# A change to a kernel

A Trainium2 kernel in Tile. Each change is traced through the code before it is run; then its result is given, and at the end why.

## The inputs

From the reference program:

~~~python
D_MODEL = 1024
BATCH = 1
SEQ = 512
DEPTH = 2
CTX_LEN = 256
GRID_W = 64
RWKV_HEADS = 4
RWKV_HEAD = 64
RWKV_DIM = RWKV_HEADS * RWKV_HEAD
DECAY_LORA = 64
AAA_LORA = 64
MV_LORA = 32
GATE_LORA = 128
LNX_EPS = 64e-5
ATT_HEADS = 8
ATT_KV_HEADS = 2
ATT_GROUP = ATT_HEADS // ATT_KV_HEADS
ATT_HEAD = 64
ATT_Q_DIM = ATT_HEADS * ATT_HEAD
ATT_KV_DIM = ATT_KV_HEADS * ATT_HEAD
ATT_SCALE = ATT_HEAD ** -0.5
WINDOW = 128
BLOCK = 128
ROPE_BASE = 10000.0
ROPE_FREQS = ATT_HEAD // 4
NEG_INF = -1e30
FOURIER_GROUPS = 4
FOURIER_GROUP_DIM = 64
FOURIER_DIM = FOURIER_GROUPS * FOURIER_GROUP_DIM
N_BRANCH = 3
D_FF = 2816
EPS = 1e-6
RWKV_COL_SIZES = (RWKV_DIM, RWKV_DIM, RWKV_DIM, DECAY_LORA, DECAY_LORA, AAA_LORA, AAA_LORA, GATE_LORA)
RWKV_COLS = sum(RWKV_COL_SIZES)
IN_SIZES = (RWKV_COLS, ATT_Q_DIM, ATT_KV_DIM, ATT_KV_DIM, FOURIER_DIM, N_BRANCH * D_MODEL)
IN_COLS = sum(IN_SIZES)
kernel_name = "hybrid_rwkv7_swa_fourier_diffusion_block"
~~~

The reference program's inputs, by name, type and shape:

~~~text
x: float32 [1, 512, 1024]
c: float32 [1, 1024]
ctx: float32 [1, 256, 1024]
c_ctx: float32 [1024]
mod_w: float32 [2, 1024, 6144]
mod_b: float32 [2, 6144]
norm_mix_pre: float32 [2, 1024]
norm_mix_post: float32 [2, 1024]
norm_ffn_pre: float32 [2, 1024]
norm_ffn_post: float32 [2, 1024]
w_in: float32 [2, 1024, 5248]
rwkv_mu: float32 [2, 2, 1152]
rwkv_w0: float32 [2, 2, 256]
rwkv_w2: float32 [2, 2, 64, 256]
rwkv_a0: float32 [2, 2, 256]
rwkv_a2: float32 [2, 2, 64, 256]
rwkv_g2: float32 [2, 128, 256]
rwkv_k_k: float32 [2, 256]
rwkv_k_a: float32 [2, 256]
rwkv_r_k: float32 [2, 256]
rwkv_lnx_w: float32 [2, 256]
rwkv_lnx_b: float32 [2, 256]
rwkv_v0: float32 [1, 256]
rwkv_v1: float32 [1, 256, 32]
rwkv_v2: float32 [1, 32, 256]
attn_sink: float32 [2, 8]
w_branch_rwkv: float32 [2, 256, 1024]
w_branch_attn: float32 [2, 512, 1024]
w_branch_fourier: float32 [2, 256, 1024]
w_out: float32 [2, 1024, 1024]
ffn_up: float32 [2, 1024, 5632]
ffn_conv_w: float32 [2, 3, 2816]
ffn_conv_b: float32 [2, 2816]
ffn_down: float32 [2, 2816, 1024]
~~~

## The kernel

This version passes the check below. Parts that the changes do not touch are left out, as marked.

~~~python
import math
from contextlib import ExitStack
import concourse.bass as bass
import concourse.tile as tile
from concourse import mybir
F32 = mybir.dt.float32
F32R = mybir.dt.float32r
BF16 = mybir.dt.bfloat16
AF = mybir.ActivationFunctionType
ALU = mybir.AluOpType
AX = mybir.AxisListType
PSUM = bass.MemoryType.PSUM
D = 1024
TL = 512
TC = 256
TT = TL + TC
DEPTH = 2
KD = D // 128
RH = 4
RWKV_DIM = 256
NRW = 9
LORA = 64
MV = 32
DFF = 2816
NF = DFF // 128
ATT_SCALE = 0.125
EPS = 1e-6
LNX_EPS = 64e-5
CH = 64
NEG = -1e30
QC = 1152
KC = QC + 512
VC = KC + 128
FC = VC + 128
GC = FC + 256
DECAY = math.exp(-0.5)
# ... lines 37 to 40 left out
class Kern:
    def __init__(self, tc, I, C, out, dbg=None):
        self.tc = tc
        self.nc = tc.nc
        self.I = I
        self.C = C
        self.out = out
        self.dbg = dbg or {}
        self.n = 0
    def pool(self, name, bufs=1, side="left", space=None):
        kw = dict(name=name, bufs=bufs)
        if space is not None:
            return self.tc.alloc_tile_pool(space=space, **kw)
        return self.tc.alloc_tile_pool(side=side, reuse_waits="tile", **kw)
    def t(self, pool, shape, tag, dt=F32, bufs=None):
        self.n += 1
        kw = {} if bufs is None else {"bufs": bufs}
        return pool.tile(list(shape), dt, tag=tag, name=f"{tag}_{self.n}", **kw)
    def ps(self, tag="x"):
        self.n += 1
        for p, bufs in reversed(self.psums):
            if tag in bufs:
                return p.tile([128, 1024 if tag == "s" else 512], F32, tag=tag, name=f"{tag}_{self.n}", bufs=bufs[tag])
        raise KeyError(tag)
    def banks(self, *cuts):
        for p, _ in reversed(self.psums):
            p.release()
        self.psums = []
        for c in cuts:
            self.bank_push(**c)
    def bank_push(self, **bufs):
        self.n += 1
        p = self.tc.alloc_tile_pool(name=f"psp{self.n}", bufs=1, space=PSUM, reuse_waits="tile")
        self.psums.append((p, bufs))
    def bank_pop(self):
        self.psums.pop()[0].release()
    def act(self, out, in_, func=AF.Copy, **kw):
        return self.nc.scalar.activation(out, in_, func, **kw)
    def dump(self, key, ap):
        if key in self.dbg:
            self.nc.sync.dma_start(out=self.dbg[key], in_=ap)
    def split(self, pool, full, tag_hi, tag_lo, n, hi_eng="act", lo_eng="pool", bufs=None):
        hi = self.t(pool, [128, n], tag_hi, F32R, bufs)
        lo = self.t(pool, [128, n], tag_lo, F32R, bufs)
        self.hilo(hi, lo, full, hi_eng, lo_eng)
        return hi, lo
    def hilo(self, hi, lo, full, hi_eng="act", lo_eng="pool"):
        nc = self.nc
        if hi_eng == "act":
            self.act(hi, full)
        elif hi_eng == "dve":
            nc.vector.tensor_copy(hi, full)
        else:
            nc.gpsimd.tensor_copy(hi, full)
        e = nc.gpsimd if lo_eng == "pool" else nc.vector
        e.tensor_tensor(lo, full, hi.bitcast(F32), ALU.subtract)
    def wload(self, src, nk=8, lo_engs=("pool",)):
# ... lines 98 to 102 left out
        while k < nk:
            n = min(4, nk - k)
            raw = self.t(self.ring, [128, 4, 128], "wr", bufs=3)
            nc.sync.dma_start(out=raw[:, :n], in_=view[:, k:k + n])
            hi = self.t(self.ring, [128, 4, 128], "wh", F32R)
            lo = self.t(self.ring, [128, 4, 128], "wl", F32R)
            self.hilo(hi[:, :n], lo[:, :n], raw[:, :n], "act", lo_engs[i % len(lo_engs)])
            out += [(hi[:, j], lo[:, j]) for j in range(n)]
# ... lines 111 to 113 left out
    def gemm3(self, ps, lhs, rhs, first=True, last=True):
        nk = len(lhs)
        for k in range(nk):
            (lh, ll), (rh, rl) = lhs[k], rhs[k]
            mm = self.nc.tensor.matmul
            mm(ps, lhsT=lh, rhs=rh, start=first and k == 0, stop=False)
            mm(ps, lhsT=lh, rhs=rl, start=False, stop=False)
            mm(ps, lhsT=ll, rhs=rh, start=False, stop=last and k == nk - 1)
    def setup(self):
# ... lines 123 to 135 left out
        self.mT = [self.t(cp, [128, 48, 2], f"mT_{l}") for l in range(DEPTH)]
        self.sT = self.t(cp, [128, KD, 32], "sT")
        self.mrow = [tc.dram_tile([4, 2, 2048], F32, name=f"mrow{l}") for l in range(DEPTH)]
        self.hd = [tc.dram_tile([TT, D], F32, name=f"hd{i}") for i in range(2 * DEPTH)]
        self.vfd = tc.dram_tile([128, 2, TT], F32, name="vfd")
        self.zd = [tc.dram_tile([8, 128, TT], F32, name=f"zd{l}") for l in range(DEPTH)]
        self.atd = [tc.dram_tile([128, KD, 2, TT], F32, name=f"atd{l}") for l in range(DEPTH)]
    def cond(self):
        nc = self.nc
        p = self.pool("condp", side="right")
        rows = self.t(p, [16, 128], "rows")
        nc.sync.dma_start(out=rows[0:8], in_=self.I["c"].rearrange("o (k p) -> (o k) p", p=128))
        nc.sync.dma_start(out=rows[8:16], in_=self.I["c_ctx"].rearrange("(k p) -> k p", p=128))
        ps = self.ps()
        nc.tensor.transpose(ps[:, :16], rows, self.ident[0:16, 0:16])
        nc.vector.memset(self.sT, 0.0)
        self.act(self.sT[:, :, 0:2].rearrange("p k s -> p s k"), ps[:, :16].rearrange("p (s k) -> p s k", k=8), AF.Silu)
        p.release()
    def vectors(self, l):
        nc, I = self.nc, self.I
# ... lines 156 to 158 left out
        def ld(dst, row, ap):
            n = ap.shape[0]
            nc.sync.dma_start(out=dst[row:row + n], in_=ap)
            return row + n
# ... lines 163 to 183 left out
    def mods(self, which, pool, tag="x", bufs=3):
        nc = self.nc
        for l, r in which:
            ps = self.ps(tag)
            for k in range(KD):
                for g in range(2):
                    mw = self.t(pool, [128, 1024], "mw", bufs=bufs)
                    c0 = r * 2048 + g * 1024
                    nc.sync.dma_start(out=mw, in_=self.I["mod_w"][l, k * 128:(k + 1) * 128, c0:c0 + 1024])
                    for c in (2 * g, 2 * g + 1):
                        nc.tensor.matmul(ps[32 * c:32 * c + 32, :], lhsT=self.sT[:, k, :],
                                         rhs=mw[:, (c - 2 * g) * 512:(c - 2 * g + 1) * 512], start=(k == 0),
                                         stop=(k == KD - 1), tile_position=(0, 32 * c))
                    yield
            msb = self.t(pool, [128, 512], "msb", bufs=1)
# ... lines 199 to 212 left out
    def advance(self, bg, n):
        for _ in range(n):
            if bg is None or next(bg, self) is self:
                return
    def gains(self, l, which):
        v = 1 if which == "mix" else 4
        row = V_NMIX if which == "mix" else V_NFFN
        G = self.t(self.cp, [128, KD, 2], f"G{l}{which}")
        self.nc.vector.scalar_tensor_tensor(
            G, self.mT[l][:, 8 * v:8 * v + 8], 1.0,
            self.V1[l][:, row:row + 8].unsqueeze(2).broadcast_to((128, KD, 2)), ALU.add, ALU.mult)
        return G, self.mT[l][:, 8 * (v - 1):8 * (v - 1) + 8]
    def rstd(self, pool, ss, n, scale, eps):
        nc = self.nc
        a = self.t(pool, [128, 8], "rs_a", bufs=2)
        r = self.t(pool, [128, 8], "rs_r", bufs=2)
        nc.gpsimd.tensor_scalar(a[:, :n], ss, scale, eps, ALU.mult, ALU.add)
        nc.gpsimd.tensor_tensor(r[:, :n], a[:, :n], self.mhalf[:, :n], ALU.pow)
        return r
    def prenorm(self, G, sh, hs, pool, atp, ntok=6):
        nc = self.nc
        xs = []
        for i in range(ntok):
# ... lines 236 to 240 left out
            nc.vector.tensor_scalar(x, hs[i], r[:, 0:1], None, ALU.mult)
            xs.append(x)
        at = []
        for k in range(KD):
            hi = self.t(atp, [128, TT], "at", F32R)
            lo = self.t(atp, [128, TT], "at", F32R)
            for s, (t0, n) in enumerate(((0, 4), (4, 2))):
                if t0 >= ntok:
# ... lines 249 to 258 left out
                e.tensor_tensor(lo[:, c0:c0 + w], full[:, :w], hi[:, c0:c0 + w].bitcast(F32), ALU.subtract)
            at.append((hi, lo))
        return at
    def proj(self, W, at, lat=True, ctx=True):
        pl = pc = None
        if lat:
            pl = self.ps("mm")
            self.gemm3(pl[:, :TL], W, [(h[:, :TL], l[:, :TL]) for h, l in at])
        if ctx:
            pc = self.ps("mm")
            self.gemm3(pc[:, :TC], W, [(h[:, TL:TT], l[:, TL:TT]) for h, l in at])
        return pl, pc
    def postnorm(self, l, r, mixes, hsrc, hdst, pool, ntok=6):
# ... lines 272 to 274 left out
        MG = []
# ... lines 276 to 280 left out
        for s in range(2 if ntok > 4 else 1):
# ... lines 282 to 284 left out
            nc.gpsimd.tensor_tensor(m, m, gp, ALU.mult)
            MG.append(m)
        hs = []
        for i in range(ntok):
# ... lines 289 to 296 left out
            nc.sync.dma_start(out=hdst(i), in_=mixes[i])
            hs.append(mixes[i])
        return hs
    def ffn(self, l, at, accp, pool, ctx=True, bg=None):
        nc = self.nc
        V2 = self.V2[l]
# ... lines 303 to 309 left out
        for f in range(NF):
            Wg = self.wload(up[:, f * 128:(f + 1) * 128])
            pg = self.proj(Wg, at, ctx=ctx)
            Wv = self.wload(up[:, DFF + f * 128:DFF + (f + 1) * 128])
            pv = self.proj(Wv, at, ctx=ctx)
            z = self.t(pool, [128, TT], "z", bufs=2)
            g = self.t(pool, [128, TT], "g", bufs=2)
# ... lines 317 to 327 left out
            self.hilo(hi[:, :n], lo[:, :n], g[:, :n], "act", "dve")
            hid.append((hi, lo))
            raw = self.t(pool, [128, D], "dr", bufs=2)
            nc.sync.dma_start(out=raw, in_=down[f * 128:(f + 1) * 128, :])
            dh = self.t(pool, [128, D], "dh", F32R, bufs=3)
            dl = self.t(pool, [128, D], "dl", F32R, bufs=3)
            self.hilo(dh, dl, raw, "act", "pool")
            dw.append((dh, dl))
            self.advance(bg, 3)
            if f % 2 == 1:
# ... lines 338 to 364 left out
    def rwkv_params(self, l, pool):
        nc, I = self.nc, self.I
# ... lines 367 to 372 left out
        V = self.V1[l]
# ... lines 374 to 386 left out
    def shift(self, l, c, pl, pc, dst, x):
        nc = self.nc
        V = self.V1[l]
        c0 = x[:, 14 + c:15 + c]
        m0 = V[:, V_MU0 + c:V_MU0 + c + 1]
        m1 = V[:, V_MU1 + c:V_MU1 + c + 1]
        for p, o, n in ((pl, 0, TL), (pc, TL, TC)):
            d = dst[:, o:o + n]
            self.act(d, p[:, :n], AF.Identity, scale=c0)
            nc.vector.scalar_tensor_tensor(d[:, 1:], p[:, :n - 1], m0, d[:, 1:], ALU.mult, ALU.add)
            nc.vector.scalar_tensor_tensor(d[:, :n - 1], p[:, 1:n], m1, d[:, :n - 1], ALU.mult, ALU.add)
    def sig(self, e, sign=1.0, eng=None):
        (eng or self.nc.vector).tensor_scalar(e, e, 0.5 * sign, 0.5 * sign, ALU.mult, ALU.add)
    def rwkv_tokens(self, l, F, P, pool, tmp):
        nc = self.nc
        x = P["x"]
        V = self.V1[l]
# ... lines 404 to 409 left out
        else:
            v1 = self.t(tmp, [128, 2, MV], "v1")
            nc.sync.dma_start(out=v1, in_=self.I["rwkv_v1"][l - 1].rearrange("(k p) c -> p k c", p=128))
            v2 = self.t(tmp, [MV, RWKV_DIM], "v2")
            nc.sync.dma_start(out=v2, in_=self.I["rwkv_v2"][l - 1])
            vf = self.t(tmp, [128, 2, TT], "vf", bufs=1)
            nc.sync.dma_start(out=vf, in_=self.vfd)
            vl = self.t(tmp, [MV, TT], "vl", bufs=1)
            for o, n in halves:
                ps = self.ps()
# ... lines 420 to 423 left out
            for k in range(2):
                for o, n in halves:
                    ps = self.ps()
                    nc.tensor.matmul(ps[:, :n], lhsT=v2[:, k * 128:(k + 1) * 128], rhs=vl[:, o:o + n], start=True,
                                     stop=True)
                    s = self.t(tmp, [128, TL], "vs", bufs=2)
                    self.act(s[:, :n], ps[:, :n], AF.Tanh, scale=0.5, bias=x[:, 23 + k:24 + k])
                    self.sig(s[:, :n])
# ... lines 432 to 434 left out
        for k in range(2):
            q = self.t(tmp, [128, TT], "kq", bufs=1)
            self.act(q, F["k"][:, k], AF.Square, scale=V[:, V_KK + k:V_KK + k + 1])
            for o, n in halves:
# ... lines 439 to 447 left out
    def wkv_features(self, l, w, F, P, wp, wt):
        nc = self.nc
        x = P["x"]
        NC = 2
        WT = NC * CH
        W = {}
        MR = self.t(wp, [128, 4 * NC, 128], "MR", bufs=2)
# ... lines 455 to 459 left out
        def rows(t, h):
            return t[64 * h:64 * h + 64]
        for d in range(2):
            lo = base + los[d]
            def flip(s):
                return s[:, :, ::-1] if d else s
            def tok(t):
                return flip(t[:, :, lo:lo + WT])
            pp = self.ps()
            for z, (lw, xx) in enumerate(((P["w2"], F["xw"]), (P["a2"], F["xa"]))):
                for k in range(2):
                    c = (2 * z + k) * WT
                    nc.tensor.matmul(pp[:, c:c + WT], lhsT=lw[64 * d:64 * d + 64, k * 128:(k + 1) * 128],
                                     rhs=xx[64 * d:64 * d + 64, lo:lo + WT], start=True, stop=True)
            sw = self.t(wt, [128, 2, WT], "wt")
            ta = self.t(wt, [128, 2, WT], "wt")
            for z, (o, b, sc) in enumerate(((sw, 2 * d, 0.5), (ta, 4 + 2 * d, -0.5))):
                for k in range(2):
# ... lines 478 to 481 left out
            L = self.t(wt, [128, 2, WT], "wt")
            nc.vector.tensor_tensor_scan(L.rearrange("p k t -> p (k t)"), self.smask, sw.rearrange("p k t -> p (k t)"),
                                         0.0, ALU.mult, ALU.add)
            kf = self.t(wt, [128, 2, WT], "wt")
            for k in range(2):
                self.act(kf[:, k], ta[:, k], AF.Identity, scale=x[:, 8 + k:9 + k], bias=x[:, 10 + k:11 + k])
            e1 = self.t(wp, [128, 2, NC, CH + 1], "e1", bufs=4)
            nc.gpsimd.memset(e1[:, :, :, 0:1], 1.0)
            self.act(e1[:, :, :, 1:], L.rearrange("p k (c t) -> p k c t", t=CH), AF.Exp, scale=-DECAY)
            e2 = self.t(wt, [128, 2, WT], "wt")
            self.act(e2, L, AF.Exp, scale=DECAY, bias=x[:, 25:26])
            nc.gpsimd.tensor_tensor(kf, kf, tok(F["k"]), ALU.mult)
# ... lines 494 to 502 left out
            BK = self.t(wp, [128, NC, 2, 128], "BK", bufs=4)
# ... lines 504 to 531 left out
    def wkv_scan(self, l, win, F, S, wb):
        nc = self.nc
        w, W, MR, los = win
        NC = 2
        TTt = self.wkv_inverse(MR, wb)
        cur = self.wkv_prep(0, S, W, wb)
        for h in range(2):
            z0 = cur[0][h][64 * h:64 * h + 64]
            if S["Z"] is None:
                nc.gpsimd.memset(z0, 0.0)
            else:
                nc.gpsimd.tensor_copy(z0, S["Z"][64 * h:64 * h + 64])
        for j in range(NC):
            nxt = self.wkv_prep(j + 1, S, W, wb) if j + 1 < NC else None
            self.wkv_step(l, w, j, F, S, W, MR, TTt, cur, nxt, wb, los)
            cur = nxt
    def wkv_inverse(self, MR, wp):
        nc = self.nc
        mm = nc.tensor.matmul
        NI = 8
        Fm = self.t(wp, [128, 16, 32], "iv", bufs=3)
        F16 = self.t(wp, [128, 16, 16], "F16", bufs=1)
        T = self.t(wp, [128, 16, 16], "T16", bufs=1)
        tmp = self.t(wp, [128, 64], "itmp", bufs=1)
        m0, m1, r1 = (self.lmask[:, z:z + 1] for z in (0, 1, 2))
        nc.vector.transpose(Fm.rearrange("l t s -> l (t s)"), MR[:, :, 0:64].rearrange("q i (b t) -> q t b i", b=4))
# ... lines 558 to 560 left out
        for q in range(15):
            n, m = 15 - q, q + 1
            t_ = tmp[:, 0:n * m].rearrange("p (a b) -> p a b", b=m)
            nc.vector.tensor_tensor(t_, F16[:, m:16, q:m].broadcast_to((128, n, m)), T[:, q:m, 0:m].broadcast_to((128, n, m)),
                                    ALU.mult)
# ... lines 566 to 623 left out
    def wkv_prep(self, j, S, W, wp):
# ... lines 625 to 631 left out
        ZV = [self.t(wp, [128, 4, 64], f"ZV{h}", bufs=2) for h in range(2)]
        XV = [self.t(wp, [128, 4, 64], f"XV{h}", bufs=2) for h in range(2)]
# ... lines 634 to 640 left out
        BT = self.t(wp, [128, 4, 128], "BT", bufs=2)
        self.act(BT, pb.rearrange("p (u t) -> p u t", u=4))
        return ZV, XV, BT
    def wkv_step(self, l, w, j, F, S, W, MR, TTt, cur, nxt, wp, los):
# ... lines 645 to 649 left out
        ZV, XV, BT = cur
# ... lines 651 to 707 left out
    def rwkv_readout(self, l, F, P, pool, tmp):
        nc = self.nc
        V = self.V1[l]
        x = P["x"]
        halves = ((0, TL), (TL, TC)) if l == 0 else ((0, TL),)
        parts = (("l", 0, TL), ("c", TL, TC))[:len(halves)]
        n = TT if l == 0 else TL
        dv = self.t(tmp, [128, 2, TT], "dv", bufs=1)
        va = self.t(tmp, [128, 2, TT], "va", bufs=1)
        out = [self.t(pool, [128, TT], "slab") for k in range(2)]
        def head_sum(src, use):
            for z, (o, w) in enumerate(halves):
                ps = self.ps()
                nc.tensor.matmul(ps[:, :w], lhsT=self.onesbd, rhs=src[z] if isinstance(src, list) else src[:, o:o + w],
                                 start=True, stop=True)
                use(ps[:, :w], slice(o, o + w), z)
        for k in range(2):
            y = [F["y" + q][:, k] for q, _, _ in parts]
            head_sum(y, lambda ps, c, z: nc.vector.scalar_tensor_tensor(dv[:, k, c], ps, -1.0 / 64, y[z], ALU.mult, ALU.add))
            sq = self.t(tmp, [128, TT], "sq", bufs=2)
            self.act(sq[:, :n], dv[:, k, :n], AF.Square)
            head_sum(sq, lambda ps, c, z: self.act(va[:, k, c], ps, AF.Ln, scale=1.0 / 64, bias=self.lneps))
        self.act(va[:, :, :n], va[:, :, :n], AF.Exp, scale=-0.5)
        for k in range(2):
            nc.vector.scalar_tensor_tensor(dv[:, k, :n], dv[:, k, :n], V[:, V_LW + k:V_LW + k + 1], va[:, k, :n], ALU.mult,
                                           ALU.mult)
            rk = self.t(tmp, [128, TT], "sq", bufs=2)
            for q, o, w in parts:
                nc.vector.scalar_tensor_tensor(rk[:, o:o + w], F["r"][:, k, o:o + w], x[:, 12 + k:13 + k], F["kb" + q][:, k],
                                               ALU.mult, ALU.mult)
            bo = self.t(tmp, [128, TT], "bo", bufs=1)
            head_sum(rk, lambda ps, c, z: nc.vector.tensor_tensor(bo[:, c], ps, F["v"][:, k, c], ALU.mult))
            nc.vector.scalar_tensor_tensor(dv[:, k, :n], dv[:, k, :n], V[:, V_LB + k:V_LB + k + 1], bo[:, :n], ALU.add,
                                           ALU.add)
            for o, w in halves:
                ps = self.ps()
                nc.tensor.matmul(ps[:, :w], lhsT=P["g2"][:, k * 128:(k + 1) * 128], rhs=F["xg"][:, o:o + w], start=True,
                                 stop=True)
                nc.vector.tensor_tensor(out[k][:, o:o + w], ps[:, :w], dv[:, k, o:o + w], ALU.mult)
        return out
    def att_consts(self):
        nc, cp, C = self.nc, self.cp, self.C
        self.rot = self.t(cp, [128, 128], "rot")
        nc.sync.dma_start(out=self.rot, in_=C["c_rot"])
        self.identb = self.t(cp, [128, 128], "identb", BF16)
        nc.vector.tensor_copy(self.identb, self.ident)
        self.mprev = self.t(cp, [128, 128], "mprev", BF16)
        nc.gpsimd.memset(self.mprev, 0.0)
        nc.gpsimd.affine_select(out=self.mprev, in_=self.mprev, pattern=[[1, 128]], compare_op=ALU.is_ge, fill=NEG, base=0,
                                channel_multiplier=-1)
        self.mnext = self.t(cp, [128, 128], "mnext", BF16)
        nc.gpsimd.memset(self.mnext, 0.0)
        nc.gpsimd.affine_select(out=self.mnext, in_=self.mnext, pattern=[[-1, 128]], compare_op=ALU.is_ge, fill=NEG, base=0,
                                channel_multiplier=1)
        self.ones = self.t(cp, [128, 128], "ones")
        nc.gpsimd.memset(self.ones, 1.0)
        self.sink = [self.t(cp, [128, 8], f"sink{l}") for l in range(DEPTH)]
        for l in range(DEPTH):
            nc.gpsimd.memset(self.sink[l], 0.0)
            for o in (0, 64):
                nc.sync.dma_start(out=self.sink[l][o:o + 1], in_=self.I["attn_sink"][l:l + 1, :])
    def rope(self, t, cos, sin, tmp):
        nc = self.nc
        ps = self.ps("a")
        nc.tensor.matmul(ps, lhsT=self.rot, rhs=t[:, :TL], start=True, stop=True)
        r = self.t(tmp, [128, TL], "rope", bufs=1)
        nc.vector.tensor_tensor(r, ps, sin, ALU.mult)
        nc.gpsimd.tensor_tensor(t[:, :TL], t[:, :TL], cos, ALU.mult)
        nc.vector.tensor_tensor(t[:, :TL], t[:, :TL], r, ALU.add)
    def kv_layout(self, k, v, pool):
        nc = self.nc
        ks = self.t(pool, [128, TT], "slab")
        nc.sync.dma_start(out=ks[0:64], in_=k[64:128])
        nc.sync.dma_start(out=ks[64:128], in_=k[0:64])
        vt = self.t(pool, [128, TT], "slab").rearrange("p (i t) -> p i t", t=128)
        for c, n in ((0, 4), (4, 2)):
            ps = self.ps("a")
            for i in range(n):
                nc.tensor.transpose(ps[:, i * 128:(i + 1) * 128], v[:, (c + i) * 128:(c + i + 1) * 128], self.ident)
            self.act(vt[:, c:c + n], ps[:, :n * 128].rearrange("p (i t) -> p i t", t=128))
        return ks, vt
    def attend(self, l, units, q, k, ks, vt, slab, pool):
        work = [(t, i0, n, i) for t, i0, n in units for i in range(i0, i0 + n)]
        ya = {}
        po = None
        prev = None
        for t, i0, n, i in work:
            cur = (t, i0, n, i, self.scores(l, t, i, q, k, ks, pool))
            if prev is not None:
                po = self.values(prev, po, vt, ya, slab, pool)
            prev = cur
        self.values(prev, po, vt, ya, slab, pool)
        return [ya[t] for t in sorted(ya)]
    def scores(self, l, t, i, q, k, ks, pool):
        nc = self.nc
        g = t // 2
        keys = [(4, 2)]
        if i < 4:
            a, b = max(0, i - 1), min(4, i + 2)
            n0 = min(2, b - a)
            keys.append((a, n0))
            if b - a > n0:
                keys.append((a + n0, b - a - n0))
        w = 128 * sum(n for _, n in keys)
        ss = [self.ps("s") for _ in range(2)]
        for hh in range(2):
            o = 64 * hh
            qq = q[t][o:o + 64, i * 128:(i + 1) * 128]
            kt = k if g == hh else ks
            ps = ss[hh]
            c = 0
            for a, n in keys:
                masked = [z for z in range(n) if a + z < 4 and abs(a + z - i) == 1]
                nc.tensor.matmul(ps[:, c:c + n * 128], lhsT=qq, rhs=kt[o:o + 64, a * 128:(a + n) * 128], start=True,
                                 stop=not masked)
                for z in masked:
                    nc.tensor.matmul(ps[:, c + z * 128:c + (z + 1) * 128], lhsT=self.identb,
                                     rhs=self.mprev if a + z < i else self.mnext, start=False, stop=z == masked[-1])
                c += n * 128
            nc.tensor.matmul(ps[:, w:w + 1], lhsT=self.ones[o:o + 64], rhs=self.sink[l][o:o + 64, 2 * t + hh:2 * t + hh + 1],
                             start=True, stop=True)
        out = []
        for hh in range(2):
            ps = ss[hh]
            st = self.t(pool, [128, 4], "st", bufs=6)
            P = self.t(pool, [128, 648], "P", bufs=6)
            nc.vector.tensor_scalar(P[:, :w + 1], ps[:, :w + 1], -1.0, None, ALU.mult, ALU.min, accum_out=st[:, 0:1])
            self.act(P[:, :w + 1], P[:, :w + 1], AF.Exp, scale=-1.0, bias=st[:, 0:1], accum_out=st[:, 1:2])
            nc.vector.reciprocal(st[:, 2:3], st[:, 1:2])
            if hh:
                self.act(P[:, :w], P[:, :w], AF.Copy, scale=st[:, 2:3])
            else:
                nc.vector.tensor_scalar(P[:, :w], P[:, :w], st[:, 2:3], None, ALU.mult)
            out.append(P)
        return [blk for a, n in keys for blk in range(a, a + n)], out
    def values(self, item, po, vt, ya, slab, pool):
        nc = self.nc
        t, i0, n, i, (blks, PP) = item
        g = t // 2
        nk = len(blks)
        w = nk * 128
        if i == i0:
            po = self.ps("a")
        pts = []
        for hh, P in enumerate(PP):
            ps = self.ps("s")
            for z in range(nk):
                c = slice(z * 128, (z + 1) * 128)
                nc.tensor.transpose(ps[:, c], P[:, c], self.ident)
            PT = self.t(pool, [128, 640], "PT", bufs=3)
            if hh:
                nc.vector.tensor_copy(PT[:, :w], ps[:, :w])
            else:
                self.act(PT[:, :w], ps[:, :w])
            pts.append(PT)
        c = (i - i0) * 128
        for z in range(nk):
            for hh in range(2):
                nc.tensor.matmul(po[64 * hh:64 * hh + 64, c:c + 128], lhsT=vt[:, blks[z], g * 64:(g + 1) * 64],
                                 rhs=pts[hh][:, z * 128:(z + 1) * 128], start=z == 0, stop=z == nk - 1,
                                 tile_position=(0, 64 * hh))
        if i == i0 + n - 1:
            if t not in ya:
                ya[t] = self.t(slab, [128, TT], "slab")
            self.act(ya[t][:, i0 * 128:(i0 + n) * 128], po[:, :n * 128])
        return po
    def fourier(self, z, ctx, pool, tmp):
        nc, C = self.nc, self.C
        ntok = 6 if ctx else 4
        dd = self.t(tmp, [128, 256], "dd", bufs=1)
        nc.sync.dma_start(out=dd, in_=C["c_dd"])
        pc = self.t(tmp, [128, 6, 2, 256], "pc", bufs=1)
        for i in range(ntok):
            ps = self.ps("a")
            for k in range(2):
                nc.tensor.matmul(ps[:, k * 256:(k + 1) * 256], lhsT=z[k][:, i * 128:(i + 1) * 128], rhs=dd, start=True,
                                 stop=True)
            self.act(pc[:, i], ps.rearrange("p (k c) -> p k c", k=2))
        y = [self.t(pool, [128, TT], "slab") for _ in range(2)]
        for name, t0, n in (("c_dft", 0, 4), ("c_dftc", 4, 2)):
            if t0 >= ntok:
                continue
            w = n * 128
            pp = self.ps("s")
            ps = [pp[:, 0:512], pp[:, 512:1024]]
            for i in range(n):
                tb = self.t(tmp, [128, 2, 512], "tb", bufs=1)
                nc.sync.dma_start(out=tb[:, :, :w], in_=C[name][i])
                for k in range(2):
                    for s in range(2):
                        nc.tensor.matmul(ps[k][:, :w], lhsT=pc[:, t0 + i, k, s * 128:(s + 1) * 128], rhs=tb[:, s, :w],
                                         start=i == 0 and s == 0, stop=i == n - 1 and s == 1)
            for k in range(2):
                self.act(y[k][:, t0 * 128:t0 * 128 + w], ps[k][:, :w])
        return y
    def mix(self, l, at, hp, A, B, release):
        nc, tc, I = self.nc, self.tc, self.I
        ctx = l == 0
        n = TT if ctx else TL
        w_in = I["w_in"][l]
        colw = lambda c: self.wload(w_in[:, c:c + 128])
        atp = at["pool"]
        at = at["tiles"]
        for k in range(KD):
            for s in range(2):
                nc.sync.dma_start(out=self.atd[l][:, k, s], in_=at[k][s].bitcast(F32))
        rp = self.pool("rp", side=B)
        P = self.rwkv_params(l, rp)
        F = {m: self.t(rp, [128, 2, TT], m) for m in ("r", "k", "v")}
        F.update({m: self.t(rp, [128, TT], m) for m in ("xw", "xa", "xg")})
        dst = [F[m][:, k] for m in ("r", "k", "v") for k in range(2)] + [F["xw"], F["xa"], F["xg"]]
        for c in (6, 7, 8, 2, 3, 4, 5, 0, 1):
            pl, pc = self.proj(colw(c * 128), at)
            self.shift(l, c, pl, pc, dst[c], P["x"])
        tmp = self.pool("rtmp", side=B)
        self.rwkv_tokens(l, F, P, rp, tmp)
        tmp.release()
        wa = self.pool("wa", side=B)
        wt = self.pool("wt", bufs=6, side=B)
        wb = self.pool("wb", side=B)
        S = {"Z": None}
        if ctx:
            F["yc"] = self.t(wb, [128, 2, TC], "yc", bufs=1)
            F["kbc"] = self.t(wb, [128, 2, TC], "kbc", bufs=1)
        with tc.high_priority():
            w0 = self.wkv_features(l, 0, F, P, wa, wt)
            w1 = self.wkv_features(l, 1, F, P, wa, wt)
            self.wkv_scan(l, w0, F, S, wb)
        stg = self.pool("stg", bufs=2, side=B)
        for j, (c, wide) in enumerate([(KC, 1), (VC, 1), (FC, ctx), (FC + 128, ctx)] + [(QC + 128 * j, ctx) for j in range(4)]):
            t = self.t(stg, [128, TT], "stg")
            pl, pc = self.proj(colw(c), at, ctx=wide)
            sc = {} if j < 4 else dict(scale=ATT_SCALE)
            self.act(t[:, :TL], pl, **sc)
            if wide:
                self.act(t[:, TL:], pc[:, :TC], **sc)
            m = TT if wide else TL
            nc.sync.dma_start(out=self.zd[l][j, :, :m], in_=t[:, :m])
        atp.release()
        self.ring.release()
        stg.release()
        self.bank_pop()
        self.bank_push(s=2, a=1)
        slab = self.pool("slab", bufs=11, side=A)
        yl = self.pool("yl", side=A)
        F["yl"] = self.t(yl, [128, 2, TL], "yl")
        F["kbl"] = self.t(yl, [128, 2, TL], "kbl")
        with tc.high_priority():
            for w in range(2, 7):
                w0, w1 = w1, self.wkv_features(l, w, F, P, wa, wt) if w < 6 else None
                self.wkv_scan(l, w0, F, S, wb)
        def back(j, wide=True):
            t = self.t(slab, [128, TT], "slab")
            m = TT if wide else TL
            nc.sync.dma_start(out=t[:, :m], in_=self.zd[l][j, :, :m])
            return t
        z = [back(2 + j, ctx) for j in range(2)]
        k_ = back(0)
        v_ = back(1)
        q = [back(4 + j, ctx) for j in range(4)]
        fp = self.pool("fp", side=A)
        yf = self.fourier(z, ctx, slab, fp)
        fp.release()
        ap = self.pool("rope", side=A)
        cos = self.t(ap, [128, TL], "cos")
        nc.sync.dma_start(out=cos, in_=self.C["c_cos"])
        sin = self.t(ap, [128, TL], "sin")
        nc.sync.dma_start(out=sin, in_=self.C["c_sin"])
        self.rope(k_, cos, sin, ap)
        for t in q:
            self.rope(t, cos, sin, ap)
        ks, vt = self.kv_layout(k_, v_, slab)
        ap.release()
        ap = self.pool("ap", side=A)
        groups = ((0, 4), (4, 2))[:2 if ctx else 1]
        ya = self.attend(l, [(t, i0, n) for t in range(4) for i0, n in groups], q, k_, ks, vt, slab, ap)
        ap.release()
        tmp = self.pool("rtmp", side=A)
        yr = self.rwkv_readout(l, F, P, slab, tmp)
        tmp.release()
        yl.release()
        wb.release()
        wt.release()
        wa.release()
        rp.release()
        self.banks(dict(mm=6, x=2))
        self.ring = self.pool("ring", bufs=4, side=A)
        at2 = self.pool("at2", bufs=2 * KD, side=A)
        at = []
        for k in range(KD):
            pr = []
            for s in range(2):
                t = self.t(at2, [128, TT], "at", F32R)
                nc.gpsimd.dma_start(out=t[:, :n], in_=self.atd[l][:, k, s, :n])
                pr.append(t)
            at.append(pr)
        mg = self.pool("mg", bufs=KD, side=B)
        yh = self.pool("yh", bufs=16, side=B)
        gp = self.pool("gp", side=B)
        bg = None
        if l == 0:
            mp = self.pool("modp", side=B)
            bg = self.mods(((0, 1), (0, 2)), mp)
        ys = []
        for t in yr + ya + yf:
            hi = self.t(yh, [128, TT], "yh", F32R)
            lo = self.t(yh, [128, TT], "yh", F32R)
            self.hilo(hi[:, :n], lo[:, :n], t[:, :n], "act", "dve")
            ys.append((hi, lo))
        branches = ((I["w_branch_rwkv"][l], ys[0:2]), (I["w_branch_attn"][l], ys[2:6]), (I["w_branch_fourier"][l], ys[6:8]))
        merged = []
        for j in range(KD):
            m = self.t(mg, [128, TT], "mg")
            for b in (1, 2, 0):
                wb_, yb = branches[b]
                gl, gc = self.proj(colw(GC + b * D + j * 128), at, ctx=ctx)
                bl, bc = self.proj(self.wload(wb_[:, j * 128:(j + 1) * 128], nk=len(yb)), yb, ctx=ctx)
                sg = self.t(gp, [128, TT], "sg", bufs=2)
                for g_, b_, o, w in ((gl, bl, 0, TL), (gc, bc, TL, TC))[:2 if ctx else 1]:
                    self.act(sg[:, o:o + w], g_[:, :w], AF.Sigmoid)
                    if b == 1:
                        nc.vector.tensor_tensor(m[:, o:o + w], b_[:, :w], sg[:, o:o + w], ALU.mult)
                    else:
                        nc.vector.tensor_tensor(sg[:, o:o + w], b_[:, :w], sg[:, o:o + w], ALU.mult)
                        nc.gpsimd.tensor_tensor(m[:, o:o + w], m[:, o:o + w], sg[:, o:o + w], ALU.add)
                self.advance(bg, 2)
            merged.append(m)
        if l == 0:
            mp.release()
        gp.release()
        yh.release()
        at2.release()
        self.ring.release()
        slab.release()
        mh = self.pool("mh", bufs=16, side=B)
        ms = []
        for m in merged:
            hi = self.t(mh, [128, TT], "mh", F32R)
            lo = self.t(mh, [128, TT], "mh", F32R)
            self.hilo(hi[:, :n], lo[:, :n], m[:, :n], "act", "dve")
            ms.append((hi, lo))
        wo = self.pool("wo", side=B)
        mixp = self.pool("mixp", bufs=6, side=A)
        ntok = 6 if ctx else 4
        mixes = [self.t(mixp, [128, D], "mix") for _ in range(ntok)]
        for half in range(2):
            cs = slice(half * 512, half * 512 + 512)
            ws = []
            for k in range(KD):
                raw = self.t(wo, [128, 512], "wor", bufs=3)
                nc.sync.dma_start(out=raw, in_=I["w_out"][l, k * 128:(k + 1) * 128, cs])
                hi = self.t(wo, [128, 512], "woh", F32R, bufs=10)
                lo = self.t(wo, [128, 512], "wol", F32R, bufs=10)
                self.hilo(hi, lo, raw, "act", "pool")
                ws.append((hi, lo))
            for i in range(ntok):
                ps = self.ps("mm")
                self.gemm3(ps, [(a[:, i * 128:(i + 1) * 128], b[:, i * 128:(i + 1) * 128]) for a, b in ms], ws)
                self.act(mixes[i][:, cs], ps)
        wo.release()
        mh.release()
        mg.release()
        return mixes, mixp
    def run(self):
        nc, I = self.nc, self.I
        self.setup()
        p0 = self.pool("modp", side="left")
        self.cond()
        self.vectors(0)
        self.advance(self.mods(((0, 0),), p0, bufs=6), 99)
        p0.release()
        self.rwkv_consts()
        self.att_consts()
        self.vectors(1)
        A, B = "right", "left"
        hp = self.pool("hp", bufs=6, side=B)
        hs = []
        src = lambda i: I["x"][0, i * 128:(i + 1) * 128] if i < 4 else I["ctx"][0, (i - 4) * 128:(i - 3) * 128]
        for i in range(6):
            h = self.t(hp, [128, D], "h")
            nc.sync.dma_start(out=h, in_=src(i))
            hs.append(h)
        above = [hp]
        for l in range(DEPTH):
            ctx = l == 0
            ntok = 6 if ctx else 4
            if l == 0:
                G, sh = self.gains(l, "mix")
            else:
                G, sh = self.gains(l, "mix")
            self.ring = self.pool("ring", bufs=4, side=A)
            atp = self.pool("atp", bufs=2 * KD, side=A)
            np_ = self.pool("np", side=B)
            at = self.prenorm(G, sh, hs, np_, atp, 6)
            np_.release()
            for p in reversed(above):
                p.release()
            self.banks(dict(x=2, y=1), dict(mm=5))
            mixes, mixp = self.mix(l, dict(tiles=at, pool=atp), hp, A, B, above)
            pn = self.pool("pn", side=A)
            h0 = src if l == 0 else (lambda i: self.hd[1][i * 128:(i + 1) * 128])
            hd = self.hd[2 * l]
            hs = self.postnorm(l, 1, mixes, h0, lambda i: hd[i * 128:(i + 1) * 128], pn, ntok)
            G, sh = self.gains(l, "ffn")
            atp = self.pool("atp", bufs=2 * KD, side=B)
            np_ = self.pool("np", side=A)
            self.banks(dict(mm=4, x=3, m=1))
            at = self.prenorm(G, sh, hs, np_, atp, ntok)
            np_.release()
            pn.release()
            mixp.release()
            accp = self.pool("accp", bufs=6, side=A)
            self.ring = self.pool("ring", bufs=4, side=B)
            fp = self.pool("ffnp", side=B)
            bg = None
            if l == 0:
                mp = self.pool("modp", side=B)
                bg = self.mods(((1, 0), (1, 1), (1, 2)), mp, "m")
            acc = self.ffn(l, at, accp, fp, ctx, bg)
            if l == 0:
                mp.release()
            fp.release()
            self.ring.release()
            atp.release()
            pn = self.pool("pn", side=A)
            last = l == DEPTH - 1
            dst = (lambda i: self.out[0, i * 128:(i + 1) * 128]) if last else (lambda i: self.hd[1][i * 128:(i + 1) * 128])
            hs = self.postnorm(l, 2, acc, lambda i: hd[i * 128:(i + 1) * 128], dst, pn, ntok)
            above = [accp, pn]
            A, B = B, A
        for p in reversed(above):
            p.release()
        self.banks()
        self.cp.release()
def shape_tables():
    import numpy as np
    f = np.float32
    c = {}
    b = np.arange(128) // 64
    c["c_onesbd"] = (b[:, None] == b[None, :]).astype(f)
    s = np.arange(128)[:, None] % 64
    t = np.arange(128)[None, :]
    g = np.where(t < 64, s < t, s <= t - 64).astype(f)
    c["c_gmask"] = np.ascontiguousarray(g)
    c["c_tinit"] = np.ascontiguousarray(np.broadcast_to(np.eye(16, dtype=f), (128, 16, 16)))
    p = np.arange(128)
    diag = (p % 32) // 16 == (p // 32) % 2
    blk = (p % 16) // 8
    c["c_lmask"] = np.stack([diag & (blk == 0), diag & (blk == 1), p % 32 >= 16, p < 0], 1).astype(f)
    pos = np.arange(TL)
    inv = (10000.0 ** (-np.arange(16, dtype=np.float32) / 16)).astype(f)
    ang = np.stack([(pos // 64).astype(f)[:, None] * inv, (pos % 64).astype(f)[:, None] * inv], 1)
    ang = np.repeat(ang[:, :, None, :], 2, 2).reshape(TL, 64)
    c["c_cos"] = np.ascontiguousarray(np.tile(np.cos(ang).T, (2, 1)).astype(f))
    c["c_sin"] = np.ascontiguousarray(np.tile(np.sin(ang).T, (2, 1)).astype(f))
    rot = np.zeros((128, 128), f)
    for m in range(128):
        if m % 32 < 16:
            rot[m + 16, m] = -1.0
        else:
            rot[m - 16, m] = 1.0
    c["c_rot"] = rot
    a64 = 2 * np.pi * np.outer(np.arange(64), np.arange(64)) / 64
    dd = np.zeros((128, 256))
    for g in range(2):
        dd[g * 64:g * 64 + 64, g * 64:g * 64 + 64] = np.cos(a64) / 8
        dd[g * 64:g * 64 + 64, 128 + g * 64:128 + g * 64 + 64] = np.sin(a64) / 8
    c["c_dd"] = dd.astype(f)
    for name, n in (("c_dft", TL), ("c_dftc", TC)):
        an = 2 * np.pi * (np.outer(np.arange(n), np.arange(n)) % n) / n
        m = np.stack([np.cos(an), -np.sin(an)], 1) / np.sqrt(n)
        c[name] = np.ascontiguousarray(m.astype(f).reshape(n // 128, 128, 2, n))
    return c
_INS = ["x", "c", "ctx", "c_ctx", "mod_w", "mod_b", "norm_mix_pre", "norm_mix_post", "norm_ffn_pre", "norm_ffn_post",
        "w_in", "rwkv_mu", "rwkv_w0", "rwkv_w2", "rwkv_a0", "rwkv_a2", "rwkv_g2", "rwkv_k_k", "rwkv_k_a", "rwkv_r_k",
        "rwkv_lnx_w", "rwkv_lnx_b", "rwkv_v0", "rwkv_v1", "rwkv_v2", "attn_sink", "w_branch_rwkv", "w_branch_attn",
        "w_branch_fourier", "w_out", "ffn_up", "ffn_conv_w", "ffn_conv_b", "ffn_down"]
def kernel(**inputs):
    import numpy as np
    import concourse.bacc as bacc
    from concourse.bass_utils import run_bass_kernel_spmd
    nc = bacc.Bacc("TRN2", target_bir_lowering=False, num_devices=1)
    arrays, I, C = {}, {}, {}
    for name in _INS:
        a = np.ascontiguousarray(inputs[name])
        arrays[f"in_{name}"] = a
        I[name] = nc.dram_tensor(f"in_{name}", a.shape, mybir.dt.from_np(a.dtype), kind="ExternalInput").ap()
    for name, a in shape_tables().items():
        arrays[name] = a
        C[name] = nc.dram_tensor(name, a.shape, mybir.dt.from_np(a.dtype), kind="ExternalInput").ap()
    out = nc.dram_tensor("out", (1, TL, D), F32, kind="ExternalOutput").ap()
    with tile.TileContext(nc) as tc:
        Kern(tc, I, C, out).run()
    r = run_bass_kernel_spmd(nc, [arrays], core_ids=[0])
    return r.results[0]["out"]
~~~

## The check

Each version is built for the chip and then run in the instruction-level simulator with its race detector on. The run must end, and the outputs must be finite and agree with the reference within bounds. A version can fail by a data race, a semaphore race, a deadlock, NaN or inf, wrong values, a read of memory that it has not written, or a refusal by the build. The simulator fills memory that was never written with NaN and refuses most reads of bytes that still belong to an earlier tile. Tile gives a tile its slot at its first write; tiles of one tag take their slots in the order in which the code first writes them, while other ready work may be reordered; a deadlock over slots is found when the kernel is built.

## Change 1, to the kernel above

~~~diff
--- before.py
+++ after.py
@@ -956,6 +956,24 @@
             for w in range(2, 7):
                 w0, w1 = w1, self.wkv_features(l, w, F, P, wa, wt) if w < 6 else None
                 self.wkv_scan(l, w0, F, S, wb)
+            wb.release()
+            wt.release()
+            wa.release()
+            tmp = self.pool("rtmp", side=B)
+            yr = self.rwkv_readout(l, F, P, slab, tmp)
+            tmp.release()
+        rp.release()
+        mg = self.pool("mg", bufs=KD, side=B)
+        self.ring = self.pool("ring", bufs=4, side=B)
+        at2 = self.pool("at2", bufs=2 * KD, side=B)
+        at = []
+        for k in range(KD):
+            pr = []
+            for s in range(2):
+                t = self.t(at2, [128, TT], "at", F32R)
+                nc.gpsimd.dma_start(out=t[:, :n], in_=self.atd[l][:, k, s, :n])
+                pr.append(t)
+            at.append(pr)
         def back(j, wide=True):
             t = self.t(slab, [128, TT], "slab")
             m = TT if wide else TL
@@ -982,27 +1000,9 @@
         groups = ((0, 4), (4, 2))[:2 if ctx else 1]
         ya = self.attend(l, [(t, i0, n) for t in range(4) for i0, n in groups], q, k_, ks, vt, slab, ap)
         ap.release()
-        tmp = self.pool("rtmp", side=A)
-        yr = self.rwkv_readout(l, F, P, slab, tmp)
-        tmp.release()
         yl.release()
-        wb.release()
-        wt.release()
-        wa.release()
-        rp.release()
         self.banks(dict(mm=6, x=2))
-        self.ring = self.pool("ring", bufs=4, side=A)
-        at2 = self.pool("at2", bufs=2 * KD, side=A)
-        at = []
-        for k in range(KD):
-            pr = []
-            for s in range(2):
-                t = self.t(at2, [128, TT], "at", F32R)
-                nc.gpsimd.dma_start(out=t[:, :n], in_=self.atd[l][:, k, s, :n])
-                pr.append(t)
-            at.append(pr)
-        mg = self.pool("mg", bufs=KD, side=B)
-        yh = self.pool("yh", bufs=16, side=B)
+        yh = self.pool("yh", bufs=16, side=A)
         gp = self.pool("gp", side=B)
         bg = None
         if l == 0:
~~~

### Trace

1. Hunks in order.
   - Hunk 1a, inside `tc.high_priority()`: `wb`, `wt`, `wa` are released after the scan loop. `rtmp` opens on side B and `rwkv_readout` runs there, writing `yr` into `slab`.
   - Hunk 1b: `rp.release()`. Then `mg` (8 slots), `ring` and `at2` (16 slots) open on B, with 16 DMAs from `atd` into `at2`. All of this precedes `back`, `fourier`, `rope`, `kv_layout` and `attend`.
   - Hunk 2: the old readout, releases and reloads go. `yh` moves from B to A, while `gp` and `modp` stay on B.

2. Pool nesting. In layer 0, A is "right" and B is "left". B holds rp, wa, wt, wb after `stg.release()`. The releases run wb, wt, wa, then rtmp opens and closes, then rp. B then grows mg, ring, at2, gp, modp and closes as modp, gp, at2, ring, with mh and wo above mg. A holds slab, yl, fp/rope/ap, then yh above slab, closed before slab. Every release meets the top of its side.

3. Space. In the merge the same pools are open as before: slab, ring, at2, mg, yh, gp, modp. Only their sides differ (22.5 + 48 KiB moves to B, 48 KiB to A), so that total does not grow. During attention, mg, ring and at2 (24 + 22.5 + 48 KiB) replace rp, wa, wt and wb. The unseen parts of those four pools prevent an exact difference.

4. PSUM in the moved readout. `head_sum` calls `self.ps()`, tag `x`. After `bank_pop()` and `bank_push(s=2, a=1)` the stack still holds `dict(x=2, y=1)`, so `x` resolves. Banks: 2 + 1 + 4 + 1 = 8. The old readout used the same tags, and nothing new shares a bank.

5. What does the readout read, and is it still held? `P`, `F["r"]`, `F["v"]` and `F["xg"]` lie in rp, released later. `F["yl"]` and `F["kbl"]` lie in yl, also released later. In layer 0 `parts` also contains `("c", TL, TC)`, so `F["yc"]` and `F["kbc"]` are read. Their tiles come from `F["yc"] = self.t(wb, [128, 2, TC], "yc", bufs=1)` and the `kbc` line beside it. `wb.release()` now precedes these reads in the code. In layer 1 `ctx` is false and neither tile exists.

6. Who could overwrite yc and kbc first? rtmp takes dv 6144, va 6144, sq 2 × 3072 and bo 3072, so 21504 bytes from wa's base. The printed tags of wa and wt alone take MR 8192, e1 4 × 1040, BK 8192 and wt 6 × 1024, about 26.7 KB. rtmp therefore ends below wb and does not cover yc. The later mg + ring + at2, 94.5 KiB from rp's base, may reach it. If a tile's release depends on all accessors, at2 waits for the readout. If the release is fixed at the call, those reads are unprotected. The printed lines show a use after release in layer 0; how the builder reports it is not shown.

7. Slots of tag `slab`, bufs=11, in order of first write, before the change: z0, z1, k, v, q0–q3 (8), yf0, yf1, ks, vt, ya0–ya3, yr0, yr1. z dies once `pc` is filled, so at vt the live tiles are k, v, q0–q3, yf0, yf1, ks, vt: 10. At the end yf 2 + ya 4 + k, ks, vt + yr 2 = 11, which is the constant exactly.

8. The same run after the change. yr0 and yr1 come first, and their last reads are `self.hilo(hi[:, :n], lo[:, :n], t[:, :n], "act", "dve")` after attention.
   - After z0, z1, k, v, q0–q3: 10 slots.
   - yf0 takes the 11th. yf1 takes a z slot, because z is read only into `pc`, before yf is evacuated. The other z slot then comes free.
   - Live now: yr 2, yf 2, k, v, q 4 = 10. ks takes the 11th.
   - vt is a twelfth live tile.

9. Can any of the eleven be freed before vt's first write? v cannot: its second chunk of transposes needs `ps("a")`, one buffer, and that bank is freed by `self.act(vt[:, c:c + n], ...)`, the write that waits for the slot. k and ks are read in `scores` and q0–q3 likewise; those scores lead to `values`, whose last matmuls need vt and hold PT until then, while PT has three buffers, `s` two and P six, so scores cannot all run ahead. yf0, yf1 and yr are read only by the merge's `hilo`.

10. Could the merge's `hilo` be hoisted above vt? It needs only yr0 and two yh tiles. yh starts at yl's base, and yl is 8192 bytes, so the first hi/lo pair (6144 bytes) covers only yl. The second pair, bytes 6144 to 12287, also covers what fp, rope and ap held, and the ap tiles are written after vt. At most yr0 could leave early, and only if the builder lets a write into yh pass ahead of the attention work. That one slot would suffice for vt: v then dies, and ya0 takes the eleventh. The deadlock is therefore real in code order, and escapable only by this long hoist.

11. Layer 1 has the same count: yr 2, yf 2, k, v, q 4, ks = 11, vt the twelfth. Layer 0 meets it first.

12. Reload of `at2`. `nc.gpsimd.dma_start(out=t[:, :n], in_=self.atd[l][:, k, s, :n])` reads what `self.atd[l][:, k, s]` received at the start of `mix`, under the same name. The Trainium skill's DMA page says one queue does not order a DMA reading what an earlier one wrote, and asks for a wait on the first one's semaphore. Tile tracks the `atd` tile and emits that wait. The operands keep their dtype and engine.

13. `hilo` into yh on A uses ScalarE and VectorE on SBUF, both legal, and `colw` uses the new `self.ring` only after its creation. These places close.

14. Weighing. Two faults stand: slab needs twelve live tiles against eleven slots, with yr held across attention, and yc and kbc are read after `wb.release()`. The second depends on how the builder treats a released tile; the first stops vt, and with it attention, in code order in both layers. The forecast is a deadlock over the slab slots, found at build, with a complaint about the released tiles as the nearest alternative.

Verdict before the run: it deadlocks (chance of passing: 9 in 100).

### Result

The version deadlocked.

~~~text
DeadlockException: Deadlock detected!
Tile mw_1062_5918 (needed by I-5919, InstDMACopy from kernel.py::192) is waiting for a slot of tag 'mw' of pool 'modp' (bufs=3); all of that tag's slots are held by mw_1045_5817, mw_1046_5821, mw_1061_5914.
Tile wh_1051_5833 (needed by I-5835, InstActivation from kernel.py::78) is waiting for a slot of tag 'wh' of pool 'ring' (bufs=4); all of that tag's slots are held by wh_1031_5719, wh_1034_5725, wh_1039_5781, wh_1048_5827.
Tile wr_1066_5928 (needed by I-5929, InstDMACopy from kernel.py::106) is waiting for a slot of tag 'wr' of pool 'ring' (bufs=3); all of that tag's slots are held by wr_1050_5831, wr_1055_5887, wr_1063_5922.
Tile a_759_4616 (needed by I-4617, InstMatmult from kernel.py::786) is waiting for a slot of tag 'a' of pool 'psp392' (bufs=1); all of that tag's slots are held by a_758_4610.
Tile slab_757_4609 (needed by I-4615, InstActivation from kernel.py::78) is waiting for a slot of tag 'slab' of pool 'slab' (bufs=11); all of that tag's slots are held by slab_678_4368, slab_679_4369, slab_720_4482, slab_721_4484, slab_722_4486, slab_723_4488, slab_724_4490, slab_725_4492, slab_734_4524, slab_735_4525, slab_756_4606.
Tile PT_786_4735 (needed by I-4736, InstTensorCopy from kernel.py::859) is waiting for a slot of tag 'PT' of pool 'ap' (bufs=3); all of that tag's slots are held by PT_774_4678, PT_776_4685, PT_784_4727.
Tile s_795_4777 (needed by I-4778, InstMatmult from kernel.py::856) is waiting for a slot of tag 's' of pool 'psp392' (bufs=2); all of that tag's slots are held by s_785_4729, s_793_4769.
If the tiles on a line above must be live at the same time, raise bufs= for their tag or give some of them another tag.
  line 1199, in kernel: with tile.TileContext(nc) as tc:
~~~

## Trying a fix

Steps 8 and 9 found it: `slab_757_4609` is vt, refused a twelfth slot while `slab_678_4368` and `slab_679_4369` hold yr. `a_759_4616` waits behind `a_758_4610`. Attention needs a place for ks and vt outside slab. Step 5's early `wb.release()` needs mending too.

~~~diff
--- before.py
+++ after.py
@@ -957,10 +957,10 @@
                 w0, w1 = w1, self.wkv_features(l, w, F, P, wa, wt) if w < 6 else None
                 self.wkv_scan(l, w0, F, S, wb)
+            tmp = self.pool("rtmp", side=B)
+            yr = self.rwkv_readout(l, F, P, slab, tmp)
+            tmp.release()
             wb.release()
             wt.release()
             wa.release()
-            tmp = self.pool("rtmp", side=B)
-            yr = self.rwkv_readout(l, F, P, slab, tmp)
-            tmp.release()
         rp.release()
         mg = self.pool("mg", bufs=KD, side=B)
@@ -987,4 +987,5 @@
         yf = self.fourier(z, ctx, slab, fp)
         fp.release()
+        kv = self.pool("kv", bufs=2, side=A)
         ap = self.pool("rope", side=A)
         cos = self.t(ap, [128, TL], "cos")
@@ -995,5 +996,5 @@
         for t in q:
             self.rope(t, cos, sin, ap)
-        ks, vt = self.kv_layout(k_, v_, slab)
+        ks, vt = self.kv_layout(k_, v_, kv)
         ap.release()
         ap = self.pool("ap", side=A)
@@ -1001,4 +1002,5 @@
         ya = self.attend(l, [(t, i0, n) for t in range(4) for i0, n in groups], q, k_, ks, vt, slab, ap)
         ap.release()
+        kv.release()
         yl.release()
         self.banks(dict(mm=6, x=2))
~~~

With ks and vt in `kv`, slab peaks at eleven: yr 2, k, v, q 4, yf 2 and one z whose slot yf1 does not need. Afterwards ya takes slots left by z, v and q. `kv` adds 6 KiB only during attention and is gone before the merge, the fuller phase. rtmp above wb matches the old readout's total, and yc and kbc stay held. Left-out pool sizes and a further fault hidden by the deadlock remain the risk. Chance of passing: 85 in 100.

The patched version passed the check.

The run confirms that eleven slab slots suffice once ks and vt have `kv`; the patched version was not run on a chip. "slab peaks at eleven" counts a z that is already dead: in code order both z tiles have had their last read when yf0 is written, so the peak of live tiles is ten. The patch cures the fault for the check and keeps the early readout and reload. "Attention needs a place for ks and vt outside slab" is too strong: vt alone outside would do. "Step 5's early `wb.release()` needs mending too" is unproven.

## Why change 1 failed

Tile gives a slot at first write, and a `slab` tile counts until its last read; that slots follow first writes is a stated rule of the check. Before the change the readout stood after `attend`, so yr took slots that attention had finished with, and at vt only ten tiles were live. After the change yr holds two slots through attention, and vt is the twelfth live tile.

On a chip. The build stops while the instructions are being ordered, so no program exists and nothing reaches a chip.

The trace in hindsight. The forecast was right. Steps 8 and 9 decided it.

Step 14 is false where it says "Two faults stand". The kernel's SBUF pools are made with `reuse_waits="tile"`: each tile of a later pool waits for the users of the earlier tiles on its bytes. That orders a later write over yc and kbc, by a tile of mg, ring or at2, after the readout, which settles step 6's doubt about an overwrite. The message names no released tile either.

Step 7 is false: "yf 2 + ya 4 + k, ks, vt + yr 2 = 11". k, ks and vt are dead once attention ends, so the need there is 8, and the old peak was 10.

Step 3 is false: "22.5". The ring's printed tags are 11 × 2048 = 22528 bytes, 22 KiB, so step 6's "94.5 KiB" is 94.

Step 10's hoist rested on a guess about builder order; yr0 still held its slot, so it did not happen.

To carry over. When a change moves a producer earlier but leaves its reader where it was, recount the live tiles of its tag at every first write in between, and compare the peak with `bufs`.
